# A change to a kernel

A Trainium2 kernel in Tile. Each change is traced through the code before it is run; then its result is given, and at the end why.

## The inputs

From the reference program:

~~~python
D_MODEL = 2048
BATCH = 1
SEQ = 256
DEPTH = 1
GRID_W = 64
EPS = 1e-6
ROPE_THETA = 10000.0
DA_HEADS = 4
DA_HEAD_DIM = 128
DA_WIDTH = DA_HEADS * 2 * DA_HEAD_DIM
Q_BLOCK = 128
NA_HEADS = 8
NA_HEAD_DIM = 128
NA_WIDTH = NA_HEADS * NA_HEAD_DIM
NA_KH_MAX = 8
NA_KW = 16
D_FF = 4 * D_MODEL
N_BRANCHES = 2
IN_SPLITS = [DA_WIDTH, DA_WIDTH, DA_WIDTH, NA_WIDTH, NA_WIDTH, NA_WIDTH, N_BRANCHES * D_MODEL]
IN_COLS = sum(IN_SPLITS)
PE_DIM = 256
MIX_WIDTH = D_MODEL
ML_WIDTH = MIX_WIDTH // 2
ML_HEADS = 4
ML_DV = ML_WIDTH // ML_HEADS
ML_DQK = ML_DV // 2
ML_QK = ML_HEADS * ML_DQK
ML_CONV = 4
ML_CHUNK = 64
HG_WIDTH = MIX_WIDTH - ML_WIDTH
HG_EXPAND = 128
HG_HEADS = HG_WIDTH // HG_EXPAND
HG_DV = HG_WIDTH // HG_HEADS
HG_FDIM = HG_HEADS * HG_EXPAND
HG_CHUNK = 64
SPLIT_SIZES = (ML_QK, ML_QK, ML_WIDTH, ML_WIDTH, ML_WIDTH, ML_HEADS, ML_HEADS,
               HG_FDIM, HG_FDIM, HG_WIDTH, HG_WIDTH)
IN_COLS_2 = sum(SPLIT_SIZES)
_drawn_inputs = setup_inputs
def setup_inputs(seed=0):
    out = dict(first_inputs(seed))
    for name, value in second_inputs(seed + 1).items():
        if name != "x":
            out[name + "_2"] = value
    return out
def setup_inputs(seed=0):
    import zlib
    import numpy as np
    out = dict(_drawn_inputs(seed))
    spreads = {}
    factors = {'na_rpb': 3.279,
     'conv_b_2': 8.0,
     'ml_b_i_2': 64.0,
     'ml_norm_w_2': 8.0,
     'hg_lb_2': 3.043,
     'hg_norm_w_2': 5.051,
     'pe_norm_w_2': 40.51}
    for name, (base, spread) in spreads.items():
        noise = np.random.default_rng([zlib.crc32(name.encode()), seed]).standard_normal(out[name].shape)
        drawn = base * np.exp(spread * noise) if base else spread * noise
        out[name] = __import__('jax').numpy.asarray(drawn.astype(out[name].dtype))
    for name, factor in factors.items():
        out[name] = (out[name] * factor).astype(out[name].dtype)
    return out
~~~

## The kernel

This version passes the check below.

~~~python
import math
from contextlib import ExitStack
import numpy as np
import concourse.bass as bass
import concourse.tile as tile
from concourse import mybir
F32 = mybir.dt.float32
F32R = mybir.dt.float32r
I8 = mybir.dt.int8
I32 = mybir.dt.int32
AF = mybir.ActivationFunctionType
ALU = mybir.AluOpType
AX = mybir.AxisListType
P = 128
T = 256
D = 2048
EPS = 1e-6
SCALE = 128.0 ** -0.5
LAMBDA_INIT = 0.8 - 0.6 * math.exp(0.0)
NEG = -1e30
C_MIX, C_MLP, C_N2, C_PE = 0, 16, 32, 48
C_SUB, C_LAM, C_CW, C_CB, C_LB, C_BIF = 64, 66, 70, 102, 110, 126
C_ML = 134
NCOL = 150
K_ID, K_ONE = 0, 128
NCONST = 256
K_WIN, K_ROPE = 0, 64
NCONST_A = 64 + 2 * T
K_U, K_TRI = 0, 128
NCONST_C = 384
class Acts:
    def __init__(self):
        self.tiles = []
    def both(self, kt):
        return self.tiles[kt // 2][:, kt % 2, :, :].rearrange("p s t -> p (s t)")
    def hi(self, kt, t=None):
        x = self.tiles[kt // 2][:, kt % 2, 0, :]
        return x if t is None else x[:, t * P : (t + 1) * P]
    def lo(self, kt, t=None):
        x = self.tiles[kt // 2][:, kt % 2, 1, :]
        return x if t is None else x[:, t * P : (t + 1) * P]
def body(nc, tc, a, tap=lambda n, x: None):
    with ExitStack() as ctx:
        _body(ctx, nc, tc, a, tap)
def _body(ctx, nc, tc, a, tap):
    V, S, G, TE = nc.vector, nc.scalar, nc.gpsimd, nc.tensor
    def pool(name, bufs=1, psum=False, stack=ctx):
        kw = {"space": bass.MemoryType.PSUM} if psum else {}
        return stack.enter_context(tc.tile_pool(name=name, bufs=bufs, **kw))
    cpool = pool("const")
    rawp = pool("raw", 3)
    wp = pool("wsplit", 4)
    actp = pool("act", 16)
    mmp = pool("mm", 4, True)
    tpp = pool("tp", 2, True)
    atp = pool("at", 2, True)
    uid = [0]
    def nm(s):
        uid[0] += 1
        return f"{s}_{uid[0]}"
    def ps_mm():
        return mmp.tile([P, 512], F32, tag="mm", name=nm("mm"))
    def ps_tp():
        return tpp.tile([P, 512], F32, tag="tp", name=nm("tp"))
    def ps_at():
        return atp.tile([P, 512], F32, tag="at", name=nm("at"))
    def act2():
        return actp.tile([P, 2, 2, T], F32R, tag="act", name=nm("act"))
    def split_w(r):
        wh = wp.tile([P, 1024], F32R, tag="wh", name=nm("wh"))
        wl = wp.tile([P, 1024], F32R, tag="wl", name=nm("wl"))
        S.activation(wh, r, AF.Copy)
        V.tensor_tensor(wl, r, wh.bitcast(F32), ALU.subtract)
        return wh, wl
    def load_unit(src):
        raw = rawp.tile([P, 2048], F32, tag="raw", name=nm("raw"))
        nc.sync.dma_start(raw, src)
        parts = []
        for h in range(2):
            parts.append(split_w(raw[:, h * 1024 : (h + 1) * 1024]))
        return parts
    pending = []
    def flush():
        while pending:
            pending.pop(0)()
    def panel(src, acts, nunits, lead=1):
        ps = [ps_mm(), ps_mm()]
        nk = nunits * 4
        def step(t, kt, parts):
            k = kt % 4
            wh, wl = (w[:, (k % 2) * 512 : (k % 2 + 1) * 512] for w in parts[k // 2])
            h, l = acts.hi(kt, t), acts.lo(kt, t)
            TE.matmul(ps[t], h, wh, start=(kt == 0), stop=False)
            TE.matmul(ps[t], h, wl, start=False, stop=False)
            TE.matmul(ps[t], l, wh, start=False, stop=(kt == nk - 1))
        last = []
        for u in range(nunits):
            parts = load_unit(src[u])
            if u >= nunits - lead:
                last.append((u, parts))
                continue
            for kt in range(4 * u, 4 * u + 4):
                for t in range(2):
                    step(t, kt, parts)
            if u == 0:
                flush()
        for t in range(2):
            for u, parts in last:
                for kt in range(4 * u, 4 * u + 4):
                    step(t, kt, parts)
        return ps
    def chunk_mm(ps, parts, acts, nk, w0=0):
        for kt in range(nk):
            i = w0 + kt
            wh, wl = (w[:, (i % 8) * P : (i % 8 + 1) * P] for w in parts[i // 8])
            if kt == nk - 1:
                TE.matmul(ps[:, 0:T], wl, acts.hi(kt), start=False, stop=False)
                TE.matmul(ps, wh, acts.both(kt), start=False, stop=True)
            else:
                TE.matmul(ps, wh, acts.both(kt), start=(kt == 0), stop=False)
                TE.matmul(ps[:, 0:T], wl, acts.hi(kt), start=False, stop=False)
    def chunk(src, acts):
        parts = load_unit(src)
        ps = ps_mm()
        chunk_mm(ps, parts, acts, 16)
        flush()
        return ps
    def halves(out, ps, lo):
        S.activation(lo, ps[:, T : 2 * T], AF.Copy)
        V.tensor_tensor(out, ps[:, 0:T], lo, ALU.add)
    cst = cpool.tile([P, NCONST], F32, name="cst")
    cols = cpool.tile([P, NCOL], F32, name="cols")
    eps = cpool.tile([P, 1], F32, name="eps")
    one1 = cpool.tile([P, 1], F32, name="one1")
    V.memset(eps, EPS)
    V.memset(one1, 1.0)
    ident = cst[:, K_ID : K_ID + P]
    ones = cst[:, K_ONE : K_ONE + P]
    def col(i):
        return cols[:, i : i + 1]
    small_n = [0]
    def small(w):
        return cpool.tile([P, w], F32, name=nm("s"))
    def rstd(ss, n, dim):
        sd = small(n)
        S.activation(sd, ss, AF.Sqrt, bias=eps, scale=1.0 / dim)
        r = small(n)
        V.reciprocal(r, sd)
        return r
    def load_sqrt(after):
        S.activation(small(1), after, AF.Sqrt)
    def split(acts, kt, src, colscale=None):
        n = src.shape[1]
        if kt // 2 == len(acts.tiles):
            acts.tiles.append(act2())
        tl = acts.tiles[kt // 2]
        if colscale is None:
            h, l = (tl[:, kt % 2 : kt % 2 + n, s, :] for s in range(2))
            S.activation(h, src, AF.Copy)
            V.tensor_tensor(l, src, h.bitcast(F32), ALU.subtract)
        else:
            for i in range(n):
                h, l = acts.hi(kt + i), acts.lo(kt + i)
                S.activation(h, src[:, i, :], AF.Copy, scale=colscale(kt + i))
                V.scalar_tensor_tensor(l, src[:, i, :], colscale(kt + i), h.bitcast(F32), ALU.mult, ALU.subtract)
    def split_T(acts, kt0, n, src, colscale=None):
        for k in range(0, n, 2):
            tp = ps_tp().rearrange("p (k t) -> p k t", t=T)
            for i in range(2):
                for t in range(2):
                    TE.transpose(tp[:, i, t * P : (t + 1) * P], src(t)[:, (k + i) * P : (k + i + 1) * P], ident)
            split(acts, kt0 + k, tp, colscale)
    def row_of(r, dst):
        ps = ps_tp()
        for t in range(2):
            dg = cpool.tile([P, P], F32, tag="diag", name=nm("diag"))
            V.tensor_scalar(dg, ident, r[:, t : t + 1], None, ALU.mult)
            TE.matmul(ps[:, t * P : (t + 1) * P], ones, dg, start=True, stop=True)
        S.activation(dst, ps[:, 0:T], AF.Copy)
    def sumsq(src, accum, junk, scale=1.0):
        S.activation(junk, src, AF.Square, scale=scale, accum_out=accum)
    xn = Acts()
    stackA = ExitStack()
    gA = pool("gA", 12, stack=stackA)
    tA = pool("tA", 1, stack=stackA)
    def g4A(shape, dt=F32):
        return gA.tile(shape, dt, tag="g4", name=nm("g4"))
    def z2(shape=(P, 512), tag="z", bufs=3, p=None):
        return (p or tA).tile(list(shape), F32, tag=tag, name=nm(tag), bufs=bufs)
    def later(tile_, src, after):
        G.tensor_copy(tile_[0:1, 0:1], after)
        nc.gpsimd.dma_start(tile_, src)
    cols0 = tA.tile([P, 16], F32, name="cols0")
    nc.gpsimd.dma_start(cols0, a["cols"][:, C_MIX : C_MIX + 16])
    S.activation(small(1), one1, AF.Copy)
    xts, raws = [], []
    for g in range(8):
        if g % 2 == 0:
            xts.append(g4A([P, 4, T]))
            raws.append(rawp.tile([P, 2048], F32, tag="raw", name=nm("raw")))
        n = 2 if g == 0 else 1
        for j in range(n):
            k0, k1 = 2 * g + 2 * j // n, 2 * g + 2 * (j + 1) // n
            nc.sync.dma_start(xts[-1][:, k0 % 4 : k0 % 4 + k1 - k0, :], a["xT"][:, k0:k1, :])
            sl = slice(j * 1024 // n, (j + 1) * 1024 // n)
            nc.sync.dma_start(raws[-1][:, g % 2 * 1024 : (g % 2 + 1) * 1024][:, sl], a["w_0"][g][:, sl])
    warm = ps_at()
    zero = tA.tile([P, 512], F32, name="zero", tag="junk", bufs=1)
    V.memset(zero, 0.0)
    for i in range(2):
        TE.matmul(warm, zero[:, 0:P], zero, start=True, stop=True)
    first = [ps_mm() for _ in range(3)] + [ps_at()]
    for g in range(8):
        xn.tiles.append(act2())
        raw = raws[g // 2][:, g % 2 * 1024 : (g % 2 + 1) * 1024]
        wh = wp.tile([P, 1024], F32R, tag="wh", name=nm("wh"))
        wl = wp.tile([P, 1024], F32R, tag="wl", name=nm("wl"))
        n = 2 if g == 0 else 1
        for j in range(2):
            kt = 2 * g + j
            c, h, x = cols0[:, kt : kt + 1], xn.hi(kt), xts[g // 2][:, kt % 4, :]
            S.activation(h, x, AF.Copy, scale=c)
            V.scalar_tensor_tensor(xn.lo(kt), x, c, h.bitcast(F32), ALU.mult, ALU.subtract)
            if j < n:
                sl = slice(j * 1024 // n, (j + 1) * 1024 // n)
                S.activation(wh[:, sl], raw[:, sl], AF.Copy)
                V.tensor_tensor(wl[:, sl], raw[:, sl], wh[:, sl].bitcast(F32), ALU.subtract)
        def mm(j, c, part):
            kt = 2 * g + j
            sl = slice((4 * j + c) * P, (4 * j + c + 1) * P)
            if part == 0:
                TE.matmul(first[c], wh[:, sl], xn.both(kt), start=(kt == 0), stop=(kt == 15))
            else:
                TE.matmul(first[c][:, 0:T], wl[:, sl], xn.hi(kt), start=False, stop=False)
        if g < 7:
            for j in range(2):
                for part in range(2):
                    for c in range(4):
                        mm(j, c, part)
        else:
            for c in range(4):
                for j, part in ((0, 0), (0, 1), (1, 1), (1, 0)):
                    mm(j, c, part)
        if g == 1:
            there = xn.hi(2 * g)[0:1, 0:1].bitcast(F32)
            cstA = tA.tile([P, NCONST_A], F32, name="cstA")
            later(cstA, a["constsA"], there)
    rope_q = cstA[:, K_ROPE : K_ROPE + 2 * T].rearrange("p (s t) -> p s t", t=T)
    def rope_chunk(ps, dst, tabs):
        z, sw, lo = (z2([P, T], "z") for _ in range(3))
        halves(z, ps, lo)
        for i in range(2):
            S.activation(sw[64 * i : 64 * i + 64], z[64 - 64 * i : 128 - 64 * i], AF.Copy)
        G.tensor_tensor(sw, sw, tabs[:, 1, :], ALU.mult)
        V.tensor_tensor(z, z, tabs[:, 0, :], ALU.mult)
        V.tensor_tensor(dst, z, sw, ALU.add)
    w_q = a["w_q"]
    qaT = [g4A([P, 4, T]) for _ in range(2)]
    for c in range(8):
        rope_chunk(first[c] if c < 4 else chunk(w_q[c - 4], xn), qaT[c // 4][:, c % 4, :], rope_q)
    later(cols, a["cols"], qaT[0][0:1, 0, 0:1])
    later(cst, a["consts"], qaT[0][0:1, 0, 0:1])
    ss1 = small(8)
    for i in range(4):
        xp = g4A([P, 2, 512])
        G.tensor_copy(xp[0:1, 0, 0:1], qaT[0][0:1, 0, 0:1])
        nc.sync.dma_start(xp, a["x"][:, :, i * 512 : (i + 1) * 512])
        for t in range(2):
            sumsq(xp[:, t, :], ss1[:, t * 4 + i : t * 4 + i + 1], z2([P, 512], "junk", 1))
    ss1r = small(2)
    V.tensor_reduce(ss1r, ss1.rearrange("p (t i) -> p t i", i=4), AX.X, ALU.add)
    r1 = rstd(ss1r, 2, D)
    r1s = small(2)
    V.tensor_scalar(r1s, r1, SCALE, None, ALU.mult)
    w_k = [chunk(w_q[4 + c], xn) for c in range(2)]
    r1row = tA.tile([P, T], F32, name="r1row")
    row_of(r1, r1row)
    rope_k = tA.tile([P, 2, T], F32, name="rope_k")
    G.tensor_tensor(rope_k, rope_q, r1row.unsqueeze(1).to_broadcast([P, 2, T]), ALU.mult)
    lam_pr = small(2)
    V.tensor_tensor(lam_pr, cols[:, C_LAM : C_LAM + 2], cols[:, C_LAM + 2 : C_LAM + 4], ALU.mult)
    lam_ps = ps_at()
    TE.matmul(lam_ps[:, 0:2], ones, lam_pr, start=True, stop=True)
    lam_e = small(2)
    S.activation(lam_e, lam_ps[:, 0:2], AF.Exp)
    neglam = small(1)
    V.tensor_scalar(neglam, lam_e[:, 1:2], lam_e[:, 0:1], LAMBDA_INIT, ALU.subtract, ALU.subtract)
    def v_panels(src, acts, r, alloc):
        vt = [alloc([P, 1024]) for _ in range(2)]
        for p in range(2):
            ps = panel(src[p], acts, 4)
            for t in range(2):
                S.activation(vt[t][:, p * 512 : (p + 1) * 512], ps[t], AF.Copy, scale=r[:, t : t + 1])
        return vt
    kaT = [g4A([P, 4, T]) for _ in range(2)]
    for c in range(8):
        rope_chunk(w_k[c] if c < 2 else chunk(w_q[4 + c], xn), kaT[c // 4][:, c % 4, :], rope_k)
    w_v = a["w_v"]
    va = v_panels(w_v[0:2], xn, r1, g4A)
    oa = Acts()
    ss_a = small(8)
    o_raw = [g4A([P, 2, 2, T]) for _ in range(2)]
    for h in range(4):
        pT_ps = ps_tp().rearrange("p (k t) -> p k t", t=T)
        for q in range(2):
            sc = ps_at().rearrange("p (c k) -> p c k", k=T)
            for c in range(2):
                i = (2 * h + c) % 4
                TE.matmul(sc[:, c, :], qaT[h // 2][:, i, q * P : (q + 1) * P], kaT[h // 2][:, i, :], start=True, stop=True)
            nmx = small(2)
            V.tensor_reduce(nmx, sc, AX.X, ALU.max, negate=True)
            V.tensor_scalar(nmx, nmx, r1s[:, q : q + 1], None, ALU.mult)
            e = z2([P, 2, T], "e", 2)
            sm = small(2)
            for c in range(2):
                S.activation(e[:, c, :], sc[:, c, :], AF.Exp, bias=nmx[:, c : c + 1], scale=r1s[:, q : q + 1], accum_out=sm[:, c : c + 1])
            rs = small(2)
            V.reciprocal(rs, sm)
            c1 = small(1)
            V.tensor_tensor(c1, rs[:, 1:2], neglam, ALU.mult)
            V.tensor_scalar(e[:, 0, :], e[:, 0, :], rs[:, 0:1], None, ALU.mult)
            pr = z2([P, T], "p", 2)
            V.scalar_tensor_tensor(pr, e[:, 1, :], c1, e[:, 0, :], ALU.mult, ALU.add)
            for k in range(2):
                TE.transpose(pT_ps[:, k, q * P : (q + 1) * P], pr[:, k * P : (k + 1) * P], ident)
        pT = z2([P, 2, T], "pT", 2)
        S.activation(pT, pT_ps, AF.Copy)
        o_ps = ps_at().rearrange("p (q v) -> p q v", v=T)
        for q in range(2):
            for k in range(2):
                TE.matmul(o_ps[:, q, :], pT[:, k, q * P : (q + 1) * P], va[k][:, h * T : (h + 1) * T], start=(k == 0), stop=(k == 1))
        S.activation(o_raw[h // 2][:, h % 2, :, :], o_ps, AF.Copy)
        for q in range(2):
            sumsq(o_raw[h // 2][:, h % 2, q, :], ss_a[:, 2 * h + q : 2 * h + q + 1], z2([P, T], "p", 2))
    rs_a = rstd(ss_a, 8, T)
    for h in range(4):
        on_t = []
        for q in range(2):
            z = z2([P, T], "p", 2)
            V.tensor_scalar(z, o_raw[h // 2][:, h % 2, q, :], rs_a[:, 2 * h + q : 2 * h + q + 1], 1.0 - LAMBDA_INIT, ALU.mult, ALU.mult)
            on_t.append(z)
        split_T(oa, 2 * h, 2, lambda t: on_t[t], lambda kt: col(C_SUB + kt % 2))
    qnT = [g4A([P, 4, T]) for _ in range(2)]
    knT = [g4A([P, 4, T]) for _ in range(2)]
    for c in range(8):
        halves(qnT[c // 4][:, c % 4, :], chunk(w_q[12 + c], xn), z2([P, T], "z"))
    for c in range(8):
        d = knT[c // 4][:, c % 4, :]
        halves(d, chunk(w_q[20 + c], xn), z2([P, T], "z"))
        G.tensor_tensor(d, d, r1row, ALU.mult)
    vn = v_panels(w_v[2:4], xn, r1, g4A)
    on = Acts()
    win = cstA[:, K_WIN : K_WIN + 64]
    bias = None
    for h in range(8):
        if h % 4 == 0:
            bias = tA.tile([P, 24, 64], F32, tag="bias", name=nm("bias"), bufs=1)
            G.tensor_copy(bias[0:1, 0, 0:1], qaT[1][0:1, 3, 0:1] if h == 0 else qnT[1][0:1, 3, 0:1])
            nc.gpsimd.dma_start(bias, a["rpb"][:, 6 * h : 6 * h + 24, :])
            G.tensor_tensor(bias, bias, win.unsqueeze(1).to_broadcast([P, 24, 64]), ALU.add)
        sc = ps_at().rearrange("p (q k) -> p q k", k=T)
        for q in range(2):
            TE.matmul(sc[:, q, :], qnT[h // 4][:, h % 4, q * P : (q + 1) * P], knT[h // 4][:, h % 4, :], start=True, stop=True)
        s2 = z2([P, 2, T], "e", 2)
        for q in range(2):
            u0 = 6 * (h % 4) + 2 - 2 * q
            V.scalar_tensor_tensor(
                s2[:, q, :], sc[:, q, :], r1s[:, q : q + 1], bias[:, u0 : u0 + 4, :].rearrange("p u c -> p (u c)"),
                ALU.mult, ALU.add,
            )
        nmx = small(2)
        V.tensor_reduce(nmx, s2, AX.X, ALU.max, negate=True)
        sm = small(2)
        for q in range(2):
            S.activation(s2[:, q, :], s2[:, q, :], AF.Exp, bias=nmx[:, q : q + 1], accum_out=sm[:, q : q + 1])
        rs = small(2)
        V.reciprocal(rs, sm)
        pT_ps = ps_tp().rearrange("p (k t) -> p k t", t=T)
        for q in range(2):
            V.tensor_scalar(s2[:, q, :], s2[:, q, :], rs[:, q : q + 1], None, ALU.mult)
            for k in range(2):
                TE.transpose(pT_ps[:, k, q * P : (q + 1) * P], s2[:, q, k * P : (k + 1) * P], ident)
        pT = z2([P, 2, T], "pT", 2)
        S.activation(pT, pT_ps, AF.Copy)
        o_ps = ps_at()[:, 0:T]
        for k in range(2):
            TE.matmul(o_ps, vn[k][:, h * P : (h + 1) * P], pT[:, k, :], start=(k == 0), stop=(k == 1))
        split(on, h, o_ps.unsqueeze(1))
    gates = [g4A([P, 4, T]) for _ in range(8)]
    for c in range(32):
        g = gates[c // 4][:, c % 4, :]
        halves(g, chunk(w_q[28 + c], xn), z2([P, T], "z"))
        G.tensor_tensor(g, g, r1row, ALU.mult)
        S.activation(g, g, AF.Sigmoid)
    mixed = Acts()
    for c in range(16):
        parts = load_unit(a["w_br"][c])
        ps = [ps_mm(), ps_mm()]
        for b, acts in enumerate((oa, on)):
            g = gates[4 * b + c // 4][:, c % 4, :]
            z, lo = z2([P, T], "zm", 4), z2([P, T], "z")
            chunk_mm(ps[b], parts, acts, 8, 8 * b)
            halves(z, ps[b], lo)
            G.tensor_tensor(g, g, z, ALU.mult)
        ga, gb = gates[c // 4][:, c % 4, :], gates[4 + c // 4][:, c % 4, :]
        V.tensor_tensor(ga, ga, gb, ALU.add)
        split(mixed, c, ga.unsqueeze(1))
    stackA.close()
    resp = pool("res")
    ee = [resp.tile([P, D], F32, name=f"ee{t}") for t in range(2)]
    res = [resp.tile([P, D], F32, name=f"res{t}") for t in range(2)]
    stackB = ExitStack()
    accp = pool("acc", 1, stack=stackB)
    tB = pool("tB", 1, stack=stackB)
    wrow = accp.tile([P, D], F32, name="wrow")
    yw = [accp.tile([P, D], F32, name=f"yw{t}") for t in range(2)]
    for t in range(2):
        nc.gpsimd.dma_start(res[t], a["x"][:, t, :])
    nc.gpsimd.dma_start(wrow, a["rows"][0:1, 0:D].to_broadcast([P, D]))
    pT = accp.tile([P, 2, T], F32, name="pT")
    nc.gpsimd.dma_start(pT, a["pT"])
    pa = Acts()
    pa.tiles.append(accp.tile([P, 2, 2, T], F32R, name="pa"))
    split(pa, 0, pT)
    def embed(u):
        parts = load_unit(a["w_pe"][u])
        for c in range(2):
            ps = [ps_at(), ps_at()] if c == 0 else [ps_mm(), ps_mm()]
            for k in range(2):
                wh, wl = (w[:, c * 512 : (c + 1) * 512] for w in parts[k])
                for t in range(2):
                    h, l = pa.hi(k, t), pa.lo(k, t)
                    TE.matmul(ps[t], h, wh, start=(k == 0), stop=False)
                    TE.matmul(ps[t], h, wl, start=False, stop=False)
                    TE.matmul(ps[t], l, wh, start=False, stop=(k == 1))
            for t in range(2):
                o = (2 * u + c) * 512
                pending.append(lambda t=t, o=o, p=ps[t]: S.activation(ee[t][:, o : o + 512], p, AF.Copy))
    def post_norm(acts, cbase, ss, more=None):
        ssn = small(8)
        for t in range(2):
            s2 = small(1)
            V.tensor_reduce(s2, ss[:, 4 * t : 4 * t + 4], AX.X, ALU.add)
            r = rstd(s2, 1, D)
            if more is not None:
                V.tensor_tensor(r, r, more[:, t : t + 1], ALU.mult)
            for p in range(4):
                sl = slice(p * 512, (p + 1) * 512)
                V.scalar_tensor_tensor(res[t][:, sl], yw[t][:, sl], r, res[t][:, sl], ALU.mult, ALU.add)
        for p in range(4):
            sl = slice(p * 512, (p + 1) * 512)
            split_T(acts, 4 * p, 4, lambda t: res[t][:, sl], lambda kt: col(cbase + kt))
            if p == 0:
                flush()
        for p in range(4):
            sl = slice(p * 512, (p + 1) * 512)
            for t in range(2):
                sumsq(res[t][:, sl], ssn[:, t * 4 + p : t * 4 + p + 1], z2([P, 512], "junk", 1, tB))
        s2n = small(2)
        V.tensor_reduce(s2n, ssn.rearrange("p (t i) -> p t i", i=4), AX.X, ALU.add)
        return rstd(s2n, 2, D)
    ss_y = small(8)
    for p in range(4):
        sl = slice(p * 512, (p + 1) * 512)
        ps = panel(a["w_out"][p], mixed, 4, 2 if p == 3 else 1)
        for t in range(2):
            if p == 3:
                load_sqrt(ss_y[:, t * 4 + 2 : t * 4 + 3])
            sumsq(ps[t], ss_y[:, t * 4 + p : t * 4 + p + 1], z2([P, 512], "junk", 1, tB))
            V.tensor_tensor(yw[t][:, sl], ps[t], wrow[:, sl], ALU.mult)
    embed(0)
    h2 = Acts()
    r2 = post_norm(h2, C_MLP, ss_y)
    nc.gpsimd.dma_start(wrow, a["rows"][0:1, D : 2 * D].to_broadcast([P, D]))
    r2q = small(2)
    V.tensor_tensor(r2q, r2, r2, ALU.mult)
    ss_d = small(8)
    for qt in range(4):
        u = Acts()
        for c in range(16):
            ps = chunk(a["w_up"][16 * qt + c], h2)
            z, lo = z2([P, T], "zu", 4, tB), z2([P, T], "z", 3, tB)
            halves(z, ps, lo)
            V.scalar_tensor_tensor(z, z, 0.0, z, ALU.max, ALU.mult)
            split(u, c, z.unsqueeze(1))
        for p in range(4):
            sl = slice(p * 512, (p + 1) * 512)
            ps = panel(a["w_down"][qt * 4 + p], u, 4, 2 if qt == 3 and p == 3 else 1)
            for t in range(2):
                if qt == 3 and p == 3:
                    load_sqrt(ss_d[:, t * 4 + 2 : t * 4 + 3])
                if qt == 0:
                    S.activation(yw[t][:, sl], ps[t], AF.Copy)
                else:
                    V.tensor_tensor(yw[t][:, sl], yw[t][:, sl], ps[t], ALU.add)
                if qt == 3:
                    sumsq(yw[t][:, sl], ss_d[:, t * 4 + p : t * 4 + p + 1], z2([P, 512], "junk", 1, tB), r2q[:, t : t + 1])
                    G.tensor_tensor(yw[t][:, sl], yw[t][:, sl], wrow[:, sl], ALU.mult)
    embed(1)
    u2 = Acts()
    r3 = post_norm(u2, C_N2, ss_d, r2q)
    stackB.close()
    stackC = ExitStack()
    gC = pool("gC", 7, stack=stackC)
    tC = pool("tC", 1, stack=stackC)
    def g4C(shape, dt=F32):
        return gC.tile(shape, dt, tag="g4", name=nm("g4"))
    def zC(shape=(P, 512), tag="z", bufs=2):
        return tC.tile(list(shape), F32, tag=tag, name=nm(tag), bufs=bufs)
    w_in2 = a["w_in2"]
    cstC = tC.tile([P, NCONST_C], F32, name="cstC")
    nc.gpsimd.dma_start(cstC, a["constsC"])
    lmask = tC.tile([P, 8, P], I8, name="lmask")
    lmask4 = g4C([P, 8, P], I32)
    nc.gpsimd.dma_start(lmask4, a["lmask"])
    G.tensor_copy(lmask, lmask4)
    lmax = small(8)
    V.tensor_tensor(lmax, cols[:, C_LB : C_LB + 8], cols[:, C_LB + 8 : C_LB + 16], ALU.max)
    le = small(16)
    for i in range(2):
        V.tensor_tensor(le[:, 8 * i : 8 * i + 8], cols[:, C_LB + 8 * i : C_LB + 8 * i + 8], lmax, ALU.subtract)
    S.activation(le, le, AF.Exp)
    lb, omlb = small(8), small(8)
    lsum = small(8)
    V.tensor_tensor(lsum, le[:, 0:8], le[:, 8:16], ALU.add)
    V.reciprocal(lsum, lsum)
    V.tensor_tensor(lb, le[:, 0:8], lsum, ALU.mult)
    V.tensor_scalar(omlb, lb, -1.0, 1.0, ALU.mult, ALU.add)
    r3row = tC.tile([P, T], F32, name="r3row")
    row_of(r3, r3row)
    w_q2 = a["w_q2"]
    hi_v = v_panels(w_in2[0:2], u2, r3, lambda s: actp.tile(s, F32, tag="act", name=nm("hi")))
    o_hg = []
    ss_h = small(16)
    def hgrn_group(g):
        f, kk, q = g4C([P, 4, T]), g4C([P, 4, T]), g4C([P, 4, T])
        for i in range(4):
            h = 4 * g + i
            z = zC([P, T], "zf", 2)
            halves(z, chunk(w_q2[8 * g + i], u2), zC([P, T], "zl", 1))
            G.tensor_tensor(z, z, r3row, ALU.mult)
            S.activation(f[:, i, :], z, AF.Sigmoid)
            S.activation(kk[:, i, :], z, AF.Sigmoid, scale=-1.0)
            V.tensor_scalar(f[:, i, :], f[:, i, :], omlb[:, h : h + 1], lb[:, h : h + 1], ALU.mult, ALU.add)
            V.tensor_scalar(kk[:, i, :], kk[:, i, :], omlb[:, h : h + 1], None, ALU.mult)
        for i in range(4):
            halves(q[:, i, :], chunk(w_q2[8 * g + 4 + i], u2), zC([P, T], "zl", 1))
        A = tC.tile([P, 3, 4, P], F32, tag="A", name=nm("A"), bufs=1)
        G.memset(A[:, 0:2], 0.0)
        def level(l):
            for blk in range(2):
                bs = slice(blk * P, (blk + 1) * P)
                ps = ps_at().rearrange("p (h t) -> p h t", t=P)
                for h in range(4):
                    TE.matmul(ps[:, h, :], kk[:, h, bs], q[:, h, bs], start=True, stop=True)
                V.copy_predicated(A[:, blk], lmask[:, l, :].unsqueeze(1).to_broadcast([P, 4, P]), ps)
        level(7)
        V.tensor_tensor(q, q, f, ALU.mult)
        tot = f.rearrange("p h t -> p (h t)")
        for l in range(7):
            b = 1 << l
            n = 1024 // (2 * b)
            level(l)
            qv = q.rearrange("p h t -> p (h t)").rearrange("p (n two b) -> p n two b", two=2, b=b)
            kv = kk.rearrange("p h t -> p (h t)").rearrange("p (n two b) -> p n two b", two=2, b=b)
            tv = tot.rearrange("p (n two) -> p n two", two=2)
            tl = tv[:, :, 0:1].to_broadcast([P, n, b])
            tr = tv[:, :, 1:2].to_broadcast([P, n, b])
            V.tensor_tensor(qv[:, :, 1, :], qv[:, :, 1, :], tl, ALU.mult)
            V.tensor_tensor(kv[:, :, 0, :], kv[:, :, 0, :], tr, ALU.mult)
            if l < 6:
                nt = zC([P, 512 >> (l % 2)], f"tot{l % 2}", 1)[:, 0:n]
                V.tensor_tensor(nt, tv[:, :, 0], tv[:, :, 1], ALU.mult)
                tot = nt
        ps = ps_at().rearrange("p (h t) -> p h t", t=P)
        for h in range(4):
            TE.matmul(ps[:, h, :], kk[:, h, 0:P], q[:, h, P:T], start=True, stop=True)
        S.activation(A[:, 2], ps, AF.Copy)
        o = g4C([P, 2, 512])
        for t in range(2):
            ps = ps_at()
            for h in range(4):
                hs = slice((4 * g + h) * P, (4 * g + h + 1) * P)
                po = ps[:, h * P : (h + 1) * P]
                if t == 0:
                    TE.matmul(po, A[:, 0, h, :], hi_v[0][:, hs], start=True, stop=True)
                else:
                    TE.matmul(po, A[:, 2, h, :], hi_v[0][:, hs], start=True, stop=False)
                    TE.matmul(po, A[:, 1, h, :], hi_v[1][:, hs], start=False, stop=True)
            S.activation(o[:, t, :], ps, AF.Copy, scale=r3[:, t : t + 1])
            sq = zC()
            G.tensor_tensor(sq, o[:, t, :], o[:, t, :], ALU.mult)
            V.tensor_reduce(
                ss_h[:, t * 8 + 4 * g : t * 8 + 4 * g + 4], sq.rearrange("p (h v) -> p h v", v=P), AX.X, ALU.add
            )
        o_hg.append(o)
    hgrn_group(0)
    hgrn_group(1)
    cq = [g4C([P, 4, T]) for _ in range(2)]
    for p in range(2):
        cin = g4C([P, 4, T + 3])
        G.memset(cin[:, :, 0:3], 0.0)
        for i in range(4):
            c = 4 * p + i
            z = zC([P, T], "zf", 2)
            halves(z, chunk(w_q2[16 + c], u2), zC([P, T], "zl", 1))
            G.tensor_tensor(cin[:, i, 3 : 3 + T], z, r3row, ALU.mult)
            d = cq[p][:, i, :]
            V.tensor_scalar(d, cin[:, i, 0:T], col(C_CW + c * 4), col(C_CB + c), ALU.mult, ALU.add)
            for k in range(1, 4):
                V.scalar_tensor_tensor(d, cin[:, i, k : k + T], col(C_CW + c * 4 + k), d, ALU.mult, ALU.add)
        for i in range(2):
            sg = zC()
            dv = cq[p][:, 2 * i : 2 * i + 2, :].rearrange("p h t -> p (h t)")
            S.activation(sg, dv, AF.Sigmoid)
            G.tensor_tensor(dv, dv, sg, ALU.mult)
    qT, kT = cq
    gw = zC()[:, 0:128]
    gwh = tC.tile([P, 128], F32R, name="gwh")
    gwl = tC.tile([P, 128], F32R, name="gwl")
    nc.gpsimd.dma_start(gw, a["w_if"])
    S.activation(gwh, gw, AF.Copy)
    V.tensor_tensor(gwl, gw, gwh.bitcast(F32), ALU.subtract)
    gps = ps_at()
    gate = tC.tile([P, 2, 8], F32, name="gate")
    for kt in range(16):
        wh, wl = gwh[:, kt * 8 : kt * 8 + 8], gwl[:, kt * 8 : kt * 8 + 8]
        if kt == 15:
            TE.matmul(gps[0:8, 0:T], wl, u2.hi(kt), start=False, stop=False)
            TE.matmul(gps[0:8, :], wh, u2.both(kt), start=False, stop=True)
        else:
            TE.matmul(gps[0:8, :], wh, u2.both(kt), start=(kt == 0), stop=False)
            TE.matmul(gps[0:8, 0:T], wl, u2.hi(kt), start=False, stop=False)
    grow = zC().rearrange("p (s t) -> p s t", t=T)[0:8]
    S.activation(grow[:, 1, :], gps[0:8, T : 2 * T], AF.Copy)
    V.tensor_tensor(grow[:, 0, :], gps[0:8, 0:T], grow[:, 1, :], ALU.add)
    gtp = ps_tp()
    for t in range(2):
        TE.transpose(gtp[:, t * 8 : t * 8 + 8], grow[:, 0, t * P : (t + 1) * P], ident[0:8, 0:8])
        V.scalar_tensor_tensor(
            gate[:, t, :], gtp[:, t * 8 : t * 8 + 8], r3[:, t : t + 1], cols[:, C_BIF : C_BIF + 8], ALU.mult, ALU.add
        )
    fpre = gate[:, :, 4:8]
    ipre = gate[:, :, 0:4]
    def s8(n="s8"):
        return cpool.tile([P, 2, 4], F32, name=nm(n))
    ab, lf, mn = s8(), s8(), s8()
    S.activation(ab, fpre, AF.Abs)
    S.activation(ab, ab, AF.Exp, scale=-1.0)
    S.activation(ab, ab, AF.Ln, bias=one1)
    V.tensor_scalar(mn, fpre, 0.0, None, ALU.min)
    V.tensor_tensor(lf, mn, ab, ALU.subtract)
    Bp = ps_at()
    U = cstC[:, K_U : K_U + P]
    TE.matmul(Bp[:, 0:4], U, lf[:, 0, :], start=True, stop=True)
    TE.matmul(Bp[:, 4:8], ones, lf[:, 0, :], start=True, stop=False)
    TE.matmul(Bp[:, 4:8], U, lf[:, 1, :], start=False, stop=True)
    Bc, aj = s8(), s8()
    V.tensor_copy(Bc, Bp[:, 0:8].rearrange("p (t h) -> p t h", h=4))
    V.tensor_tensor(aj, ipre, Bc, ALU.subtract)
    rp = ps_at()
    for t in range(2):
        TE.transpose(rp[0:4, t * P : (t + 1) * P], aj[:, t, :], ident)
    mrows = g4C([4, 2 * (P + T) + T])
    rows = [mrows[:, i * (P + T) : (i + 1) * (P + T)] for i in range(2)]
    for i in range(2):
        G.memset(rows[i][:, 0:P], -3.0e38)
    V.tensor_copy(rows[0][:, P:], rp[0:4, 0:T])
    for i in range(8):
        s = 1 << i
        src, dst = rows[i % 2], rows[(i + 1) % 2]
        V.tensor_tensor(dst[:, P:], src[:, P:], src[:, P - s : P + T - s], ALU.max)
    mrow = mrows[:, 2 * (P + T) :]
    V.tensor_scalar(mrow, rows[0][:, P:], 0.0, None, ALU.max)
    mp = ps_at()
    for t in range(2):
        TE.transpose(mp[:, t * 4 : t * 4 + 4], mrow[:, t * P : (t + 1) * P], ident[0:4, 0:4])
    fl = s8()
    V.tensor_tensor(fl, mp[:, 0:8].rearrange("p (t h) -> p t h", h=4), Bc, ALU.add)
    S.activation(fl, fl, AF.Exp, scale=-1.0)
    vx = [g4C([P, 4, 257]) for _ in range(2)]
    for t in range(2):
        G.memset(vx[t][:, :, 256:257], 1.0)
    for p in range(2):
        ps = panel(w_in2[2 + p], u2, 4)
        for t in range(2):
            S.activation(
                vx[t][:, 2 * p : 2 * p + 2, 0:256], ps[t].rearrange("p (h v) -> p h v", v=256), AF.Copy,
                scale=r3[:, t : t + 1],
            )
    num = [actp.tile([P, 1024], F32, tag="act", name=nm("num")) for _ in range(2)]
    dm, ss_m = s8(), s8()
    tri2 = cstC[:, K_TRI : K_TRI + T]
    for h in range(4):
        mb = ps_tp()[:, 0:T]
        TE.matmul(mb, ident[0:4, h : h + 1].to_broadcast([4, P]), mrow, start=True, stop=True)
        sp = ps_at()
        TE.matmul(sp[:, 0:T], kT[:, h, 0:P], qT[:, h, :], start=True, stop=True)
        TE.matmul(sp[:, T : T + P], kT[:, h, P:T], qT[:, h, P:T], start=True, stop=True)
        e = zC()
        V.tensor_tensor(e[:, 0:T], tri2, mb, ALU.subtract)
        V.tensor_tensor(e[:, T : T + P], tri2[:, 0:P], mb[:, P:T], ALU.subtract)
        S.activation(e[:, 0:T], e[:, 0:T], AF.Exp, bias=aj[:, 0, h : h + 1])
        S.activation(e[:, T : T + P], e[:, T : T + P], AF.Exp, bias=aj[:, 1, h : h + 1])
        V.scalar_tensor_tensor(e[:, 0 : T + P], sp[:, 0 : T + P], SCALE, e[:, 0 : T + P], ALU.mult, ALU.mult)
        for t in range(2):
            np_ = ps_at()[:, 0:257]
            if t == 0:
                TE.matmul(np_, e[:, 0:P], vx[0][:, h, :], start=True, stop=True)
            else:
                TE.matmul(np_, e[:, P:T], vx[0][:, h, :], start=True, stop=False)
                TE.matmul(np_, e[:, T : T + P], vx[1][:, h, :], start=False, stop=True)
            S.activation(num[t][:, h * 256 : (h + 1) * 256], np_[:, 0:256], AF.Copy)
            S.activation(dm[:, t, h : h + 1], np_[:, 256:257], AF.Abs)
            sumsq(num[t][:, h * 256 : (h + 1) * 256], ss_m[:, t, h : h + 1], zC([P, 256], "zl", 1))
    V.tensor_tensor(dm, dm, fl, ALU.max)
    V.tensor_tensor(dm, dm, dm, ALU.mult)
    V.tensor_scalar(dm, dm, EPS * 256.0, None, ALU.mult)
    V.tensor_tensor(ss_m, ss_m, dm, ALU.add)
    sd = s8()
    S.activation(sd, ss_m, AF.Sqrt, scale=1.0 / 256.0)
    rm = s8()
    V.reciprocal(rm, sd)
    rh = rstd(ss_h, 16, P)
    y = Acts()
    so = [actp.tile([P, 1024], F32, tag="act", name=nm("so")) for _ in range(2)]
    for p in range(2):
        ps = panel(w_in2[4 + p], u2, 4)
        sl = slice(p * 512, (p + 1) * 512)
        for t in range(2):
            S.activation(so[t][:, sl], ps[t], AF.Sigmoid, scale=r3[:, t : t + 1])
    for p in range(2):
        ps = panel(w_in2[6 + p], u2, 4)
        sl = slice(p * 512, (p + 1) * 512)
        for t in range(2):
            sz = zC()
            S.activation(sz, ps[t], AF.Sigmoid, scale=r3[:, t : t + 1])
            V.scalar_tensor_tensor(sz, ps[t], r3[:, t : t + 1], sz, ALU.mult, ALU.mult)
            G.tensor_tensor(so[t][:, sl], so[t][:, sl], sz, ALU.mult)
            for h in (2 * p, 2 * p + 1):
                hs = slice(h * 256, (h + 1) * 256)
                V.scalar_tensor_tensor(so[t][:, hs], num[t][:, hs], rm[:, t, h : h + 1], so[t][:, hs], ALU.mult, ALU.mult)
        pending.append(lambda p=p, sl=sl: split_T(y, 4 * p, 4, lambda t: so[t][:, sl], lambda kt: col(C_ML + kt)))
    for g in range(2):
        o = o_hg[g]
        for t in range(2):
            ov = o[:, t, :].rearrange("p (h v) -> p h v", v=P)
            rb = rh[:, t * 8 + 4 * g : t * 8 + 4 * g + 4].unsqueeze(2).to_broadcast([P, 4, P])
            G.tensor_tensor(ov, ov, rb, ALU.mult)
    for p in range(2):
        ps = panel(w_in2[8 + p], u2, 4)
        o = o_hg[p]
        for t in range(2):
            sg = zC()
            S.activation(sg, ps[t], AF.Sigmoid, scale=r3[:, t : t + 1])
            V.scalar_tensor_tensor(sg, ps[t], r3[:, t : t + 1], sg, ALU.mult, ALU.mult)
            V.tensor_tensor(o[:, t, :], o[:, t, :], sg, ALU.mult)
        pending.append(lambda p=p, o=o: split_T(y, 8 + 4 * p, 4, lambda t: o[:, t, :], lambda kt: col(C_ML + kt)))
    flush()
    stackC.close()
    stackD = ExitStack()
    eD = pool("eD", 1, stack=stackD)
    tD = pool("tD", 1, stack=stackD)
    wfin = eD.tile([P, D], F32, name="wfin")
    nc.gpsimd.dma_start(wfin, a["rows"][0:1, 2 * D : 3 * D].to_broadcast([P, D]))
    h3 = Acts()
    ss4 = small(8)
    for p in range(4):
        sl = slice(p * 512, (p + 1) * 512)
        ps = panel(a["w_out2"][p], y, 4)
        for t in range(2):
            V.tensor_tensor(res[t][:, sl], res[t][:, sl], ps[t], ALU.add)
        pending.append(lambda p=p, sl=sl: split_T(h3, 4 * p, 4, lambda t: res[t][:, sl], lambda kt: col(C_PE + kt)))
        for t in range(2):
            sumsq(res[t][:, sl], ss4[:, t * 4 + p : t * 4 + p + 1], z2([P, 512], "junk", 1, tD))
    s24 = small(2)
    V.tensor_reduce(s24, ss4.rearrange("p (t i) -> p t i", i=4), AX.X, ALU.add)
    r4 = rstd(s24, 2, D)
    flush()
    ss5 = small(16)
    def gate_in(p, t, i, ps):
        sl = slice(p * 512 + i * T, p * 512 + (i + 1) * T)
        g = z2([P, T], p=tD, tag="g", bufs=6)
        S.activation(g, ps[:, i * T : (i + 1) * T], AF.Sigmoid, scale=r4[:, t : t + 1])
        if p == 3 and i == 1:
            load_sqrt(g[:, 0:1])
        gated = z2([P, T], p=tD, tag="g", bufs=6)
        V.tensor_tensor(gated, g, ee[t][:, sl], ALU.mult)
        V.tensor_tensor(res[t][:, sl], res[t][:, sl], gated, ALU.add)
        sumsq(res[t][:, sl], ss5[:, t * 8 + 2 * p + i : t * 8 + 2 * p + i + 1], z2([P, T], "junk", 1, tD))
        if not (p == 3 and t == 1):
            G.tensor_tensor(res[t][:, sl], res[t][:, sl], wfin[:, sl], ALU.mult)
    def finish(t):
        s25 = small(1)
        V.tensor_reduce(s25, ss5[:, t * 8 : t * 8 + 8], AX.X, ALU.add)
        r5 = rstd(s25, 1, D)
        if t == 0:
            S.activation(small(1), r5, AF.Sigmoid)
        sl = [slice(p * 512, (p + 1) * 512) for p in range(4)]
        out = a["out"][:, t, :]
        if t == 0:
            for p in range(4):
                V.tensor_scalar(res[t][:, sl[p]], res[t][:, sl[p]], r5, None, ALU.mult)
            nc.sync.dma_start(out, res[t])
        else:
            for p in range(2):
                S.activation(res[t][:, sl[p]], res[t][:, sl[p]], AF.Copy, scale=r5)
                nc.scalar.dma_start(out[:, sl[p]], res[t][:, sl[p]])
            V.tensor_scalar(res[t][:, sl[2]], res[t][:, sl[2]], r5, None, ALU.mult)
            nc.sync.dma_start(out[:, sl[2]], res[t][:, sl[2]])
            V.scalar_tensor_tensor(res[t][:, sl[3]], res[t][:, sl[3]], r5, wfin[:, sl[3]], ALU.mult, ALU.mult)
            nc.sync.dma_start(out[:, sl[3]], res[t][:, sl[3]])
    for p in range(4):
        ps = panel(a["w_pg"][p], h3, 4, 2 if p == 3 else 1)
        for t in range(2):
            for i in range(2):
                gate_in(p, t, i, ps[t])
            if p == 3:
                finish(t)
    stackD.close()
def _pack(w, kper=4, cols=512):
    k, c = w.shape
    w = w.reshape(k // (P * kper), kper, P, c // cols, cols).transpose(3, 0, 2, 1, 4)
    return np.ascontiguousarray(w).reshape(c // cols, k // (P * kper), P, kper * cols)
def _packc(w):
    k, c = w.shape
    w = w.reshape(k // P, P, c // P, P).transpose(2, 1, 0, 3)
    return np.ascontiguousarray(w).reshape(c // P, P, k)
def _consts():
    f = np.float32
    j = np.arange(P)[:, None]
    t = np.arange(P)[None, :]
    c = np.zeros((P, NCONST), f)
    c[:, K_ID : K_ID + P] = np.eye(P)
    c[:, K_ONE : K_ONE + P] = 1.0
    ca = np.zeros((P, NCONST_A), f)
    q = np.arange(P)[:, None] % 64
    k = np.arange(64)[None, :]
    start = np.clip(q - 8, 0, 48)
    ca[:, K_WIN : K_WIN + 64] = np.where((k >= start) & (k < start + 16), 0.0, NEG)
    inv = f(1.0) / (f(10000.0) ** (np.arange(0, 128, 2, dtype=f) / f(128)))
    ang = np.arange(T, dtype=f)[:, None] * inv[None, :].astype(f)
    ca[:, K_ROPE : K_ROPE + T] = np.tile(np.cos(ang).T, (2, 1))
    ca[:, K_ROPE + T : K_ROPE + 2 * T] = np.concatenate([-np.sin(ang).T, np.sin(ang).T])
    cc = np.zeros((P, NCONST_C), f)
    cc[:, K_U : K_U + P] = j <= t
    cc[:, K_TRI : K_TRI + P] = np.where(j > t, NEG, 0.0)
    m = np.zeros((P, 8, P), np.int32)
    for l in range(7):
        m[:, l] = ((t >> l) & 1 == 1) & ((t >> l) == (j >> l) + 1)
    m[:, 7] = j == t
    return c, ca, cc, m
def prep(i):
    f = lambda n: np.asarray(i[n])
    d = {}
    x = f("x")[0]
    d["x"] = np.ascontiguousarray(x.reshape(2, P, D).transpose(1, 0, 2))
    d["xT"] = np.ascontiguousarray(x.reshape(T, 16, P).transpose(2, 1, 0))
    w1 = f("w_in")[0]
    d["w_0"] = np.ascontiguousarray(w1[:, 0:512].reshape(8, 2, P, 512).transpose(0, 2, 1, 3)).reshape(8, P, 1024)
    d["w_q"] = np.concatenate([_packc(w1[:, s:e]) for s, e in ((512, 2048), (3072, 5120), (6144, 10240))])
    d["w_v"] = np.concatenate([_pack(w1[:, s:e]) for s, e in ((2048, 3072), (5120, 6144))])
    d["w_br"] = np.concatenate([_packc(f("w_branch_a")[0]), _packc(f("w_branch_b")[0])], axis=2)
    d["w_out"] = _pack(f("w_out")[0])
    d["w_up"] = _packc(f("w_up")[0])
    wd = f("w_down")[0]
    d["w_down"] = np.concatenate([_pack(wd[q * 2048 : (q + 1) * 2048]) for q in range(4)])
    w2 = f("w_in_2")[0]
    o = np.cumsum([0, 512, 512, 1024, 1024, 1024, 4, 4, 1024, 1024, 1024, 1024])
    mq, mv, mo, mz = o[0], o[2], o[3], o[4]
    hq, hf, hi, hg = o[7], o[8], o[9], o[10]
    sec = [(hf, 512), (hq, 512), (hf + 512, 512), (hq + 512, 512), (mq, 1024)]
    d["w_q2"] = np.concatenate([_packc(w2[:, s : s + n]) for s, n in sec])
    d["w_in2"] = np.concatenate([_pack(w2[:, s : s + 1024]) for s in (hi, mv, mo, mz, hg)])
    d["w_if"] = np.ascontiguousarray(w2[:, o[5] : o[7]].reshape(16, P, 8).transpose(1, 0, 2)).reshape(P, 128)
    d["w_out2"] = _pack(f("w_out_2")[0])
    d["w_pg"] = _pack(f("w_pg_2")[0])
    d["w_pe"] = _pack(f("w_pe_2")[0], 2, 1024)[:, 0]
    d["pT"] = np.ascontiguousarray(f("p_2")[0, 0].reshape(T, 2, P).transpose(2, 1, 0))
    cc = lambda v: v.reshape(-1, P).T
    cw = f("conv_w_2")[0].reshape(4, 8, P).transpose(2, 1, 0).reshape(P, 32)
    d["cols"] = np.ascontiguousarray(np.concatenate([
        cc(f("norm_mix_pre")[0]), cc(f("norm_mlp_pre")[0]), cc(f("norm_w_2")[0]), cc(f("pe_norm_w_2")[0]),
        cc(f("subln_w")[0]), cc(f("lam_q1")[0]), cc(f("lam_q2")[0]), cc(f("lam_k1")[0]), cc(f("lam_k2")[0]),
        cw, cc(f("conv_b_2")[0]), cc(f("hg_lb_2")[0]), cc(f("hg_lb_2")[1]),
        np.tile(f("ml_b_i_2"), (P, 1)), np.tile(f("ml_b_f_2"), (P, 1)),
        cc(f("ml_norm_w_2")[0]), cc(f("hg_norm_w_2")[0]),
    ], axis=1))
    d["rows"] = np.concatenate([
        f("norm_mix_post")[0], f("norm_mlp_post")[0], f("final_norm_w_2"),
    ])[None, :]
    rp = f("na_rpb")[0]
    s = (np.arange(P) // 64)[:, None, None]
    c = (np.arange(P) % 64)[:, None, None]
    u = np.arange(6)[None, :, None]
    k = np.arange(64)[None, None, :]
    dr = u - 2 - s + 7
    dc = np.clip(k - c + 15, 0, 30)
    b = rp[:, dr, dc]
    d["rpb"] = np.ascontiguousarray(b.transpose(1, 0, 2, 3)).reshape(P, 48, 64)
    d["consts"], d["constsA"], d["constsC"], d["lmask"] = _consts()
    return d
def kernel(**inputs):
    import concourse.bacc as bacc
    from concourse.bass_utils import run_bass_kernel_spmd
    arrays = prep(inputs)
    nc = bacc.Bacc("TRN2", target_bir_lowering=False, num_devices=1)
    aps = {n: nc.dram_tensor(f"in_{n}", v.shape, mybir.dt.from_np(v.dtype), kind="ExternalInput").ap() for n, v in arrays.items()}
    aps["out"] = nc.dram_tensor("out_0", (P, 2, D), F32, kind="ExternalOutput").ap()
    with tile.TileContext(nc) as tc:
        body(nc, tc, aps)
    r = run_bass_kernel_spmd(nc, [{f"in_{n}": v for n, v in arrays.items()}], core_ids=[0])
    out = np.asarray(r.results[0]["out_0"])
    return np.ascontiguousarray(out.transpose(1, 0, 2)).reshape(1, T, D)
~~~

## The check

Each version is built for the chip and then run in the instruction-level simulator with its race detector on. The run must end, and the outputs must be finite and agree with the reference within bounds. A version can fail by a data race, a semaphore race, a deadlock, NaN or inf, wrong values, a read of memory that it has not written, or a refusal by the build. The simulator fills memory that was never written with NaN and refuses most reads of bytes that still belong to an earlier tile. Tile gives a tile its slot at its first write; tiles of one tag take their slots in the order in which the code first writes them, while other ready work may be reordered; a deadlock over slots is found when the kernel is built. The race detector takes semaphore waits and drains, with what follows from them, as order. Queue order serves between TensorE's matmuls and transposes, except in the row-tile case below; on another engine it does not order a compute instruction's write after an earlier compute instruction's read, whatever the distance. It also counts as data races, when nothing orders them, two engines on one PSUM bank and 32-partition quadrant, reads included; two matmuls from different row tiles of one tiling mode into one bank and quadrant; and two Pool instructions in which different Q7 cores both read or both write the same 16 partitions, the cores being counted from each operand's start partition. A wait on an engine's compute instruction covers its earlier compute instructions. Most reads of SBUF or PSUM bytes last written under another tensor's name are refused, padding included.

## Change 1, to the kernel above

~~~diff
--- before.py
+++ after.py
@@ -170,12 +170,12 @@
                 for t in range(2):
                     TE.transpose(tp[:, i, t * P : (t + 1) * P], src(t)[:, (k + i) * P : (k + i + 1) * P], ident)
             split(acts, kt0 + k, tp, colscale)
-    def row_of(r, dst):
+    def row_of(r, dst, dg):
         ps = ps_tp()
         for t in range(2):
-            dg = cpool.tile([P, P], F32, tag="diag", name=nm("diag"))
-            V.tensor_scalar(dg, ident, r[:, t : t + 1], None, ALU.mult)
-            TE.matmul(ps[:, t * P : (t + 1) * P], ones, dg, start=True, stop=True)
+            V.tensor_scalar(dg[:, t * P : (t + 1) * P], ident, r[:, t : t + 1], None, ALU.mult)
+        for t in range(2):
+            TE.matmul(ps[:, t * P : (t + 1) * P], ones, dg[:, t * P : (t + 1) * P], start=True, stop=True)
         S.activation(dst, ps[:, 0:T], AF.Copy)
     def sumsq(src, accum, junk, scale=1.0):
         S.activation(junk, src, AF.Square, scale=scale, accum_out=accum)
@@ -272,9 +272,9 @@
     r1 = rstd(ss1r, 2, D)
     r1s = small(2)
     V.tensor_scalar(r1s, r1, SCALE, None, ALU.mult)
-    w_k = [chunk(w_q[4 + c], xn) for c in range(2)]
+    w_k = [chunk(w_q[4 + c], xn) for c in range(3)]
     r1row = tA.tile([P, T], F32, name="r1row")
-    row_of(r1, r1row)
+    row_of(r1, r1row, z2([P, 512], "junk", 1))
     rope_k = tA.tile([P, 2, T], F32, name="rope_k")
     G.tensor_tensor(rope_k, rope_q, r1row.unsqueeze(1).to_broadcast([P, 2, T]), ALU.mult)
     lam_pr = small(2)
@@ -294,7 +294,7 @@
         return vt
     kaT = [g4A([P, 4, T]) for _ in range(2)]
     for c in range(8):
-        rope_chunk(w_k[c] if c < 2 else chunk(w_q[4 + c], xn), kaT[c // 4][:, c % 4, :], rope_k)
+        rope_chunk(w_k[c] if c < 3 else chunk(w_q[4 + c], xn), kaT[c // 4][:, c % 4, :], rope_k)
     w_v = a["w_v"]
     va = v_panels(w_v[0:2], xn, r1, g4A)
     oa = Acts()
@@ -526,8 +526,15 @@
     V.reciprocal(lsum, lsum)
     V.tensor_tensor(lb, le[:, 0:8], lsum, ALU.mult)
     V.tensor_scalar(omlb, lb, -1.0, 1.0, ALU.mult, ALU.add)
+    gw = zC()[:, 0:128]
+    gwp = tC.tile([P, 256], F32R, name="gwp")
+    nc.gpsimd.dma_start(gw, a["w_if"])
+    gw4 = gw.rearrange("p (b c) -> p b c", c=32)
+    gh, gl = (gwp.rearrange("p (b s c) -> p b s c", s=2, c=32)[:, :, i, :] for i in range(2))
+    S.activation(gh, gw4, AF.Copy)
+    V.tensor_tensor(gl, gw4, gh.bitcast(F32), ALU.subtract)
     r3row = tC.tile([P, T], F32, name="r3row")
-    row_of(r3, r3row)
+    row_of(r3, r3row, zC())
     w_q2 = a["w_q2"]
     hi_v = v_panels(w_in2[0:2], u2, r3, lambda s: actp.tile(s, F32, tag="act", name=nm("hi")))
     o_hg = []
@@ -615,31 +622,21 @@
             S.activation(sg, dv, AF.Sigmoid)
             G.tensor_tensor(dv, dv, sg, ALU.mult)
     qT, kT = cq
-    gw = zC()[:, 0:128]
-    gwh = tC.tile([P, 128], F32R, name="gwh")
-    gwl = tC.tile([P, 128], F32R, name="gwl")
-    nc.gpsimd.dma_start(gw, a["w_if"])
-    S.activation(gwh, gw, AF.Copy)
-    V.tensor_tensor(gwl, gw, gwh.bitcast(F32), ALU.subtract)
+    fold = small(8)[0:40]
+    V.tensor_tensor(fold, ident[0:40, 0:8], ident[0:40, 32:40], ALU.add)
     gps = ps_at()
     gate = tC.tile([P, 2, 8], F32, name="gate")
     for kt in range(16):
-        wh, wl = gwh[:, kt * 8 : kt * 8 + 8], gwl[:, kt * 8 : kt * 8 + 8]
-        if kt == 15:
-            TE.matmul(gps[0:8, 0:T], wl, u2.hi(kt), start=False, stop=False)
-            TE.matmul(gps[0:8, :], wh, u2.both(kt), start=False, stop=True)
-        else:
-            TE.matmul(gps[0:8, :], wh, u2.both(kt), start=(kt == 0), stop=False)
-            TE.matmul(gps[0:8, 0:T], wl, u2.hi(kt), start=False, stop=False)
-    grow = zC().rearrange("p (s t) -> p s t", t=T)[0:8]
-    S.activation(grow[:, 1, :], gps[0:8, T : 2 * T], AF.Copy)
-    V.tensor_tensor(grow[:, 0, :], gps[0:8, 0:T], grow[:, 1, :], ALU.add)
+        c0 = kt // 4 * 64 + kt % 4 * 8
+        TE.matmul(gps[0:40, :], gwp[:, c0 : c0 + 40], u2.both(kt), start=(kt == 0), stop=(kt == 15))
+    grow = zC()[0:40]
+    S.activation(grow, gps[0:40, :], AF.Copy)
     gtp = ps_tp()
     for t in range(2):
-        TE.transpose(gtp[:, t * 8 : t * 8 + 8], grow[:, 0, t * P : (t + 1) * P], ident[0:8, 0:8])
-        V.scalar_tensor_tensor(
-            gate[:, t, :], gtp[:, t * 8 : t * 8 + 8], r3[:, t : t + 1], cols[:, C_BIF : C_BIF + 8], ALU.mult, ALU.add
-        )
+        o = gtp[:, t * 8 : t * 8 + 8]
+        for i in range(2):
+            TE.matmul(o, grow[:, i * T + t * P : i * T + (t + 1) * P], fold, start=(i == 0), stop=(i == 1))
+        V.scalar_tensor_tensor(gate[:, t, :], o, r3[:, t : t + 1], cols[:, C_BIF : C_BIF + 8], ALU.mult, ALU.add)
     fpre = gate[:, :, 4:8]
     ipre = gate[:, :, 0:4]
     def s8(n="s8"):
~~~

### Trace

1. The hunks.
- H1: `row_of` takes a caller's `dg` [P,512] tile. Two V writes of 128 columns, then two matmuls into a `tp` bank. The cpool tag "diag" disappears.
- H2: `w_k` holds 3 chunks (tag "mm", 4 bufs). `row_of(r1, ...)` uses tA tag "junk", bufs 1.
- H3: the `kaT` loop uses `w_k[c]` for c < 3.
- H4: the `w_if` load moves ahead of `row_of(r3)`. New tile `gwp` [P,256] F32R. tC tag "z" (bufs 2) gets `gw` and `dg`.
- H5: new `fold` [40,8]. One matmul per kt into `gps[0:40, :]`. `grow` is [40,512]. The transposes become accumulating matmuls into `gtp`.

2. H1. For t=0, V writes `dg[:, 0:128]`; for t=1, `dg[:, 128:256]`. The matmuls read exactly those ranges, so columns 256:512 are never read. Both matmuls are `start=True, stop=True` into columns 0:128 and 128:256 of one bank. The Trainium skill, "PSUM — Partial Sum Buffer", states that the start flag clears bits and not data, so the first result survives. `S.activation(dst, ps[:, 0:T])` reads only written columns.

3. H2, tag "junk". Can the single slot deadlock? The order of first writes is `zero`, eight `sumsq` junk tiles, then `dg`. `dg` depends on `r1`, which depends on `ss1`, which is produced by those same eight `sumsq` instructions. They are complete and releasable before `dg` is written. No later tA "junk" tile exists, since the attention `sumsq` uses tag "p". No cycle forms.

4. H2/H3, tag "mm" with 4 slots. Allocation order: `first[0..2]`, q chunks 4..7, `w_k[0..2]`, then k chunks 3..7.
- The q chunks are released by `halves` inside `rope_chunk` with `rope_q`, independent of `r1`.
- `w_k[0..2]` hold three slots until `halves(z, ps, lo)` in the `kaT` loop. Chunk c=3 takes the fourth.
- Could TensorE block on an "mm" slot ahead of the `row_of` matmuls? Those write a `tp` slot, and `lam_ps` an `at` slot, both ahead of chunk c=3 in the code.
- `rope_chunk` takes three "z" tiles (bufs 3). For c=0, `z` and `sw` release after `rope_k` is ready, which needs `row_of` and `rope_q`.
- Indices: c=0,1,2 use `w_q[4..6]`, and c=3..7 use `w_q[7..11]`. Each is used once, the same set as before.
Three held plus one free leaves the chain able to advance.

5. H4, tag "z" in tC, 2 slots of [P,512]. First writes: `gw` (DMA), `dg`, then `sq` in `hgrn_group`.
- `gw` is released after the S copy and V subtract that follow it directly, and these wait on nothing later.
- `dg` is released after its two matmuls.
- tC space may need stackB's release, as `cstC` does; stackB's last users are in `post_norm`, earlier in program order.
- Space: `gwp` is 1024 B, replacing `gwh` + `gwl` at 512 B each. "diag" (512 B) is removed and `fold` adds 32 B, so there is no growth.

6. H4, layout of `gwp`. `w_if` column kt*8+j holds the weight of k-tile kt, gate j. `gw4` is [P,4,32], where block b holds kt = 4b..4b+3. In `gwp`, column b*64 + s*32 + c is hi for s=0 and lo for s=1.
- `gh` writes columns 0:32, 64:96, 128:160 and 192:224; `gl` writes the rest. All 256 columns are written under the name `gwp`.
- Both writers output F32R. `gl` reads `gh.bitcast(F32)` after the S write, an edge on one tile that the framework tracks.
- Both SBUF inputs of the subtract start at partition 0.

7. H5, gate matmuls, `c0 = kt // 4 * 64 + kt % 4 * 8`.
- kt=0: columns 0:40. Hi(0) is at 0:8 and lo(0) at 32:40.
- kt=3: 24:64. Hi(3) is at 24:32 and lo(3) at 56:64.
- kt=6: c0=80, 80:120. Hi(6) is at 80:88 and lo(6) at 96+16=112:120.
- kt=15: c0=216, 216:256. Hi is at 216:224 and lo at 248:256, in bounds.
Output rows 0:8 accumulate wh·x, rows 32:40 wl·x, and rows 8:32 mismatched but finite products. All 16 matmuls cover the same 40 partitions × 512 fp32 columns, one bank. The first has start and the last has stop, so the group is clean.
Is M=40 legal for float32r? The passing shape was 8 columns. 40 is likewise a multiple of 8, the output starts at partition 0, K=128, and the stationary offsets are multiples of 32 B. The Trainium skill does not say whether float32r restricts the column count, so a small build risk stays. K=128 uses all rows, so no second row tile is involved.

8. `fold`. `ident[0:40, 0:8] + ident[0:40, 32:40]` gives fold[p,j] = 1 for p=j or p=32+j, and zero on rows 8:32. Both inputs start at partition 0, the same quadrant. Only rows 0:40 are written and read. `cst` was loaded long before by `later(cst, ...)`.

9. `grow`. `S.activation(grow, gps[0:40, :], AF.Copy)` reads partitions 0:40 and all 512 columns, all written by the group, and writes [40,512] in a "z" slot. Previous "z" users are the `sg` tiles, released after the G multiply. The later `e = zC()` tiles wait only on the four fold matmuls.

10. Fold matmuls. The stationary operand is `grow[:, ...]` [40,128] in fp32, the moving one `fold` [40,8], and the output [128,8].
- t=0: columns 0:128 (i=0, activations hi) and 256:384 (i=1, lo).
- t=1: columns 128:256 and 384:512.
The sum is wh·h + wl·h + wh·l + wl·l per token and gate: the old three terms plus a tiny true term. Rows 8:32 are multiplied by zero and are finite, because `gwp` and `u2` are fully written.
- t=0's group closes before t=1's start clears the bank's bits, as matmuls complete in program order; columns 0:8 keep their data.
- The V read of t=0 and the TensorE write of t=1 share one bank inside one tile, and the framework serializes such two-engine pairs.
- All four matmuls start at partition 0, the same row tile.
- Precision: fp32 operands against 0/1 weights; the values enter the gates essentially unrounded.

11. Removed blocks. The removed V add on `grow` and the transposes carried only data edges, now replaced by S→TensorE (`grow`) and V→TensorE (`fold`) edges on tracked tiles. `ipre` = columns 0:4 and `fpre` = 4:8 keep their order.

12. Weighing. No certain fault was found: slots do not cycle, every read is written, and the values match. The riskiest new access is `gwp[:, c0 : c0 + 40]`, closed by `gh`/`gl` covering all 256 columns and by `fold` zeroing rows 8:32. The remaining risk is a build refusal of the 40-wide shapes. The forecast is a pass.

Verdict before the run: it passes the check (chance of passing: 82 in 100).

### Result

The version passed the check.

## Why change 1 passed

A near version failed with a data race:

~~~text
PsumBankConflict: PSUM bank conflict (core 0): PE WRITE(tp_2384_13660) and the earlier PE WRITE(tp_2384_13660) both use PSUM bank 4, partitions 0-31, and nothing orders them: the earlier instruction is PE instruction #8305 and engine PE is only synchronized with PE instructions through #8295. PSUM collision: two Tensor Engine matmuls from different row tiles (stationary operands at SBUF partitions 0 and 32, tiling mode 32x128) write the same PSUM bank quadrant (partitions 0-127 and 0-127) without ordering. The PE array runs different row tiles of one tiling mode concurrently; on trn2 this is NRT error 1004 (PSUM_COLLISION) at 4 or more fp32 columns per matmul and silently wrong sums at 1-2 c [cut]
~~~

From that version to this one:

~~~diff
--- before.py
+++ after.py
@@ -623,4 +623,6 @@
             G.tensor_tensor(dv, dv, sg, ALU.mult)
     qT, kT = cq
+    fold = small(8)[0:40]
+    V.tensor_tensor(fold, ident[0:40, 0:8], ident[0:40, 32:40], ALU.add)
     gps = ps_at()
     gate = tC.tile([P, 2, 8], F32, name="gate")
@@ -633,7 +635,6 @@
     for t in range(2):
         o = gtp[:, t * 8 : t * 8 + 8]
-        for i, (p0, c0) in enumerate(((0, 0), (0, T), (32, 0))):
-            rows = slice(p0, p0 + 8)
-            TE.matmul(o, grow[rows, c0 + t * P : c0 + (t + 1) * P], ident[rows, rows], start=(i == 0), stop=(i == 2))
+        for i in range(2):
+            TE.matmul(o, grow[:, i * T + t * P : i * T + (t + 1) * P], fold, start=(i == 0), stop=(i == 1))
         V.scalar_tensor_tensor(gate[:, t, :], o, r3[:, t : t + 1], cols[:, C_BIF : C_BIF + 8], ALU.mult, ALU.add)
     fpre = gate[:, :, 4:8]
~~~

The change packs hi and lo gate weights into one stationary operand `gwp[:, c0 : c0 + 40]`, so `grow` holds the hi products on partitions 0:8 and the lo products on 32:40. These must be summed into one PSUM region, `o = gtp[:, t * 8 : t * 8 + 8]`.

The near version summed them with slices `grow[rows, ...]` at `p0` = 0, 0 and 32. The message reports exactly that: stationary operands at SBUF partitions 0 and 32, tiling mode 32x128, both writing bank 4 of a `tp` tile, unordered. The pair is likely the `(32, 0)` matmul and a neighbour at partition 0. The rule stands in the message and in the Trainium skill, "PSUM — Partial Sum Buffer": different row tiles may not write one bank at the same time, and 4 or more fp32 columns raise error 1004. Here `o` has 8 columns.

This version contracts over all 40 rows at once: `TE.matmul(o, grow[:, ...], fold, ...)`. All four matmuls start at partition 0, one row tile, so TensorE queue order suffices. `V.tensor_tensor(fold, ident[0:40, 0:8], ident[0:40, 32:40], ALU.add)` selects rows j and 32+j and zeroes rows 8:32. Behaviour on the chip: not run.

The trace in hindsight. No step that the verdict rests on is found false. Step 9's "wait only on the four fold matmuls" holds for the slot of `grow` alone: tag "z" has two slots, so other `e` tiles wait on the last `sg` tile or on an earlier `e`, and no cycle follows. Step 10 decided it: "All four matmuls start at partition 0, the same row tile" is the property the near version lacked. Step 12 ranked `gwp[:, c0 : c0 + 40]` as the riskiest access rather than the fold matmuls. The column counts of step 7 hold on recount (kt=6: 80:120, lo at 112:120; kt=15: 216:256). The result settles the doubt of steps 7 and 12: the build accepts the 40-column float32r operand and the 40-row `fold`. It also shows no slot deadlock with three `w_k` tiles held. The precision remark in step 10 was assumed; the simulator pass supports it within bounds only.

To carry over. When small-K matmuls accumulate into one PSUM tile, check the start partition of each stationary operand: slices starting at 0 and 32 are different row tiles, and in one tiling mode queue order does not keep them apart in one bank and quadrant.
